# A change to a kernel

A Trainium2 kernel in Tile. Each change is traced through the code before it is run; then its result is given, and at the end why.

## The inputs

From the reference program:

~~~python
D_MODEL = 1024
BATCH = 1
SEQ = 512
DEPTH = 1
PLE_DIM = 256
ATTN_WIDTH = D_MODEL // 2
CONV_WIDTH = D_MODEL - ATTN_WIDTH
ATTN_HEAD_DIM = 64
N_ATTN_HEADS = ATTN_WIDTH // (2 * ATTN_HEAD_DIM)
ATTN_V_DIM = 2 * ATTN_HEAD_DIM
QK_COLS = N_ATTN_HEADS * 2 * ATTN_HEAD_DIM
V_COLS = N_ATTN_HEADS * ATTN_V_DIM
IN_COLS = 2 * QK_COLS + V_COLS + 2 * CONV_WIDTH
CONV_KERNEL = 31
ROPE_THETA = 10000.0
Q_BLOCK = 128
N_PEER_HEADS = 8
N_KEYS = 128
N_EXPERTS = N_KEYS * N_KEYS
PEER_TOPK = 16
PEER_QUERY_DIM = 256
PEER_HALF = PEER_QUERY_DIM // 2
PEER_CHUNK = 128
EPS = 1e-6
kernel_name = "hymba_conv_diffattn_peer_ple"
_drawn_inputs = setup_inputs
def setup_inputs(seed: int = 0) -> dict:
    key = jax.random.key(seed)
    ks = jax.random.split(key, 24)
    f32 = jnp.float32
    nrm = lambda k, shape, s: jax.random.normal(k, shape, f32) * s
    gain = lambda k, shape: 1.0 + 0.02 * jax.random.normal(k, shape, f32)
    L, D = DEPTH, D_MODEL
    return {
        "x": nrm(ks[0], (BATCH, SEQ, D), 1.0),
        "p": nrm(ks[1], (DEPTH, BATCH, SEQ, PLE_DIM), 1.0),
        "attn_norm_g": gain(ks[2], (L, D)),
        "w_in": nrm(ks[3], (L, D, IN_COLS), D ** -0.5),
        "lambda_q1": nrm(ks[4], (L, ATTN_HEAD_DIM), 0.1),
        "lambda_k1": nrm(ks[5], (L, ATTN_HEAD_DIM), 0.1),
        "lambda_q2": nrm(ks[6], (L, ATTN_HEAD_DIM), 0.1),
        "lambda_k2": nrm(ks[7], (L, ATTN_HEAD_DIM), 0.1),
        "subln_g": gain(ks[8], (L, ATTN_V_DIM)),
        "conv_w": nrm(ks[9], (L, CONV_KERNEL, CONV_WIDTH), CONV_KERNEL ** -0.5),
        "conv_b": nrm(ks[10], (L, CONV_WIDTH), 0.02),
        "conv_ln_g": gain(ks[11], (L, CONV_WIDTH)),
        "conv_ln_b": nrm(ks[12], (L, CONV_WIDTH), 0.02),
        "w_out": nrm(ks[13], (L, D, D), D ** -0.5),
        "ffn_norm_g": gain(ks[14], (L, D)),
        "peer_wq": nrm(ks[15], (L, D, N_PEER_HEADS * PEER_QUERY_DIM), D ** -0.5),
        "peer_keys": nrm(ks[16], (L, 2, N_KEYS, PEER_HALF), PEER_HALF ** -0.5),
        "peer_u": nrm(ks[17], (L, N_EXPERTS, D), D ** -0.5),
        "peer_v": nrm(ks[18], (L, N_EXPERTS, D), N_PEER_HEADS ** -0.5),
        "ple_norm_g": gain(ks[19], (L, D)),
        "ple_w_gate": nrm(ks[20], (L, D, D), D ** -0.5),
        "ple_w_proj": nrm(ks[21], (L, PLE_DIM, D), PLE_DIM ** -0.5),
        "final_norm_g": gain(ks[22], (D,)),
    }
def setup_inputs(seed=0):
    import zlib
    import numpy as np
    out = dict(_drawn_inputs(seed))
    spreads = {}
    factors = {'subln_g': 8.811,
     'conv_ln_g': 10.033,
     'conv_ln_b': 19.228,
     'ffn_norm_g': 7.935,
     'ple_norm_g': 200.0,
     'final_norm_g': 22.378}
    for name, (base, spread) in spreads.items():
        noise = np.random.default_rng([zlib.crc32(name.encode()), seed]).standard_normal(out[name].shape)
        drawn = base * np.exp(spread * noise) if base else spread * noise
        out[name] = __import__('jax').numpy.asarray(drawn.astype(out[name].dtype))
    for name, factor in factors.items():
        out[name] = (out[name] * factor).astype(out[name].dtype)
    return out
~~~

## The kernel

This version passes the check below.

~~~python
from contextlib import ExitStack
import numpy as np
import concourse.bass as bass
import concourse.tile as tile
from concourse import mybir
from concourse._compat import with_exitstack
F32 = mybir.dt.float32
F32R = mybir.dt.float32r
BF16 = mybir.dt.bfloat16
F16 = mybir.dt.float16
U32 = mybir.dt.uint32
I32 = mybir.dt.int32
AF = mybir.ActivationFunctionType
OP = mybir.AluOpType
AX = mybir.AxisListType
PSUM = bass.MemoryType.PSUM
S, D = 512, 1024
NT = S // 128
KT = D // 128
H, HD = 4, 64
TAPS = 31
NH, NK, TOPK = 8, 128, 16
HC = 2 * NH
NA = 3
TA = NA * 128
AHEAD = 24
SPILL = 16
GT = 32
NG = TA // GT
GB = 8
AQ = "sync"
GQ = "sync"
NTAP, BAT, WARM, XB = 0, 1, 12, 3
EMB0, EMBN, TAP0, TAPD = 7, 8, 4, 2
HOUT, EMB, MIX = 1, 6, 2
RATE, LATE = 1.3, 8
EVERY = 3
FIRST, STEP, PU = 12, 2, 34
ACT_EVERY = 4
GS = 16384.0
EPS = 1e-6
LAMBDA_INIT = 0.2
NEG = -3.0e38
class Stop(Exception):
    pass
def f32(ap):
    return ap.bitcast(F32)
@with_exitstack
def hymba_layer(ctx: ExitStack, tc: tile.TileContext, I, out, dbg=None, stop=None):
    nc = tc.nc
    dbg = dbg or {}
    V, A, P, T = nc.vector, nc.scalar, nc.gpsimd, nc.tensor
    def load(dst, src):
        nc.sync.dma_start(dst, src)
    def tap(name, ap):
        if name in dbg:
            nc.sync.dma_start(dbg[name], ap)
    def split(src, hi, lo):
        A.activation(hi, src, AF.Copy)
        V.tensor_tensor(lo, src, f32(hi), op=OP.subtract)
    def mm3(ps, wh, wl, xh, xl, first, last):
        T.matmul(ps, wh, xh, start=first, stop=False)
        T.matmul(ps, wh, xl, start=False, stop=False)
        T.matmul(ps, wl, xh, start=False, stop=last)
    def rsqrt(pool, v, scale, E=V):
        shape = list(v.shape)
        a, y, w = (pool.tile(shape, F32, name="rsq%d" % i, bufs=2) for i in range(3))
        V.tensor_scalar(a, v, scale, EPS, op0=OP.mult, op1=OP.add)
        V.tensor_scalar(w.bitcast(I32), a.bitcast(I32), 1, None, op0=OP.logical_shift_right)
        V.tensor_scalar(y.bitcast(I32), w.bitcast(I32), -1.0, float(0x5F3759DF), op0=OP.mult, op1=OP.add)
        for _ in range(3):
            if shape[1] == 1:
                E.scalar_tensor_tensor(w, y, a, y, op0=OP.mult, op1=OP.mult)
            else:
                E.tensor_tensor(w, y, y, op=OP.mult)
                E.tensor_tensor(w, w, a, op=OP.mult)
            E.tensor_scalar(w, w, -0.5, 1.5, op0=OP.mult, op1=OP.add)
            E.tensor_tensor(y, y, w, op=OP.mult)
        return y
    const = ctx.enter_context(tc.tile_pool(name="const", bufs=1))
    def cload(name, shape, src, pool=None):
        t = (pool or att).tile(shape, F32, name=name)
        load(t, src)
        return t
    psf = tc.alloc_tile_pool(name="psf", bufs=6, space=PSUM)
    def bank():
        return psf.tile([128, 512], F32, name="bank")
    def bank2():
        return psf.tile([128, 512], F32, name="bank2", bufs=2)
    mid = tc.alloc_tile_pool(name="mid", bufs=1)
    cH = mid.tile([128, KT, S], F32R, name="cH")
    cL = mid.tile([128, KT, S], F32R, name="cL")
    cy = mid.tile([128, 4, S], F32, name="cy")
    att = tc.alloc_tile_pool(name="att", bufs=1, side="right")
    inp = tc.alloc_tile_pool(name="inp", bufs=1)
    ones = const.tile([128, 128], F32, name="ones")
    V.memset(ones, 1.0)
    eps = const.tile([128, 1], F32, name="eps")
    V.memset(eps, EPS)
    A.activation(att.tile([128, 1], F32, name="first"), eps, AF.Identity)
    warm = bank2()
    for _ in range(WARM):
        T.matmul(warm[:, 0:128], ones, ones, start=True, stop=True)
    g1 = cload("g1", [128, KT], I["g1"])
    xTs = []
    raw0, hi0, lo0 = (inp.tile([128, KT, 128], d, name=n, bufs=b) for d, n, b in ((F32, "wraw", 3), (F32R, "whi", 2), (F32R, "wlo", 2)))
    for k in range(KT):
        if k in (0, 2):
            load(raw0[:, 2 * k:2 * k + 4], I["w_in"][16, :, 2 * k:2 * k + 4])
        xT = inp.tile([128, S], F32, name="xT", bufs=XB)
        load(xT, I["xT"][:, k])
        xTs.append(xT)
    aH = inp.tile([128, KT, S], F32R, name="aH")
    aL = inp.tile([128, KT, S], F32R, name="aL")
    for k in range(KT):
        if k in (0, 2):
            ks = slice(2 * k, 2 * k + 4)
            split(raw0[:, ks], hi0[:, ks], lo0[:, ks])
        A.activation(aH[:, k], xTs[k], AF.Identity, scale=g1[:, k:k + 1])
        V.scalar_tensor_tensor(aL[:, k], xTs[k], g1[:, k:k + 1], f32(aH[:, k]), op0=OP.mult, op1=OP.subtract)
    def weight(src, shape):
        raw = inp.tile(shape, F32, name="wraw", bufs=3)
        load(raw, src)
        hi = inp.tile(shape, F32R, name="whi", bufs=2)
        lo = inp.tile(shape, F32R, name="wlo", bufs=2)
        split(raw, hi, lo)
        return hi, lo
    def proj(i, w=None):
        hi, lo = w or weight(I["w_in"][i], [128, KT, 128])
        ps = bank()
        for k in range(KT):
            mm3(ps, hi[:, k], lo[:, k], aH[:, k], aL[:, k], k == 0, k == KT - 1)
        return ps
    PADW = TAPS - 1
    u = mid.tile([128, 4, PADW + S], F32, name="u")
    V.memset(u[:, :, 0:PADW], 0.0)
    qz = att.tile([128, H, 2, S], F32, name="qz")
    for h in range(H):
        P.memset(qz[64:128, h, 0], 0.0)
        P.memset(qz[0:64, h, 1], 0.0)
    kr = att.tile([128, H, S], F32, name="kr")
    vn = att.tile([128, NT, S], F32, name="vn")
    pgs = proj(12 + 4, (hi0, lo0))
    ident = cload("ident", [128, 128], I["ident"], const)
    iota = cload("iota", [128, 128], I["iota"].to_broadcast([128, 128]), const)
    convw = cload("convw", [128, 4, TAPS], I["convw"], mid)
    convb = cload("convb", [128, 4], I["convb"], mid)
    r1 = att.tile([128, S], F32, name="r1")
    ss = att.tile([128, NT, 2], F32, name="ss")
    for t in range(NT):
        for n in range(2):
            xt = inp.tile([128, S], F32, name="xT", bufs=XB)
            load(xt, I["x"][t * 128:t * 128 + 128, n * S:n * S + S])
            A.activation(xt, xt, AF.Square, accum_out=ss[:, t, n:n + 1])
    rn = att.tile([128, NT], F32, name="rn")
    V.tensor_tensor(rn, ss[:, :, 0], ss[:, :, 1], op=OP.add)
    rn = rsqrt(att, rn, 1.0 / D)
    rp = bank2()
    for t in range(NT):
        rb = inp.tile([128, 128], F32, name="rb", bufs=2)
        V.tensor_scalar(rb, ones, rn[:, t:t + 1], None, op0=OP.mult)
        T.matmul(rp[:, t * 128:t * 128 + 128], rb, ident, start=True, stop=True)
    A.activation(r1, rp, AF.Copy)
    for ct in range(4):
        pg = pgs if ct == 0 else proj(12 + 4 + ct)
        sg = inp.tile([128, S], F32, name="sg", bufs=2)
        V.tensor_tensor(sg, pg, r1, op=OP.mult)
        A.activation(sg, sg, AF.Sigmoid)
        pv = proj(12 + ct)
        cvr = inp.tile([128, S], F32, name="cvr", bufs=2)
        V.tensor_tensor(cvr, pv, r1, op=OP.mult)
        V.tensor_tensor(u[:, ct, PADW:], cvr, sg, op=OP.mult)
    perm = cload("perm", [128, 128], I["perm"])
    cos = cload("cos", [128, S], I["cos"])
    sin = cload("sin", [128, S], I["sin"])
    cmask = cload("cmask", [128, 128], I["cmask"])
    clng = cload("clng", [128, 4], I["clng"], mid)
    clnb = cload("clnb", [128, 4], I["clnb"], mid)
    subg = cload("subg", [128, 1], I["subg"])
    lams = cload("lams", [128, 4, HD], I["lams"].to_broadcast([128, 4, HD]))
    maskb = att.tile([128, 128], BF16, name="maskb")
    identb = att.tile([128, 128], BF16, name="identb")
    A.activation(maskb, cmask, AF.Copy)
    A.activation(identb, ident, AF.Copy)
    V.tensor_tensor(cos, cos, r1, op=OP.mult)
    V.tensor_tensor(sin, sin, r1, op=OP.mult)
    lp = att.tile([128, 2, HD], F32, name="lp")
    lam = att.tile([128, 4], F32, name="lam")
    V.tensor_tensor(lp, lams[:, 0::2], lams[:, 1::2], op=OP.mult)
    V.tensor_reduce(lam[:, 0:2], lp, axis=AX.X, op=OP.add)
    A.activation(lam[:, 0:2], lam[:, 0:2], AF.Exp)
    V.tensor_tensor(lam[:, 2:3], lam[:, 1:2], lam[:, 0:1], op=OP.subtract)
    V.tensor_scalar(lam[:, 3:4], lam[:, 2:3], -LAMBDA_INIT, None, op0=OP.add)
    nlam = lam[:, 3:4]
    V.tensor_scalar(subg, subg, 1.0 - LAMBDA_INIT, None, op0=OP.mult)
    vps = [bank() for _ in range(NT)]
    for k2 in range(KT // 2):
        hi, lo = weight(I["w_v"][k2], [128, 2, S])
        for j in range(2):
            k = 2 * k2 + j
            for t in range(NT):
                sl = slice(t * 128, t * 128 + 128)
                mm3(vps[t], aH[:, k, sl], aL[:, k, sl], hi[:, j], lo[:, j], k == 0, k == KT - 1)
    for t in range(NT):
        A.activation(vn[:, t], vps[t], AF.Identity, scale=rn[:, t:t + 1])
    def qk(h):
        for isk in range(2):
            ps = proj(4 * isk + h)
            raw = inp.tile([128, S], F32, name="qraw", bufs=2)
            A.activation(raw, ps, AF.Copy, scale=1.0 if isk else HD ** -0.5)
            pp = bank2()
            T.matmul(pp, perm, raw, start=True, stop=True)
            rot = inp.tile([128, S], F32, name="rot", bufs=2)
            V.tensor_tensor(rot, pp, sin, op=OP.mult)
            V.tensor_tensor(raw, raw, cos, op=OP.mult)
            if isk:
                V.tensor_tensor(kr[:, h], raw, rot, op=OP.add)
            else:
                for c in range(2):
                    sl = slice(c * HD, c * HD + HD)
                    V.tensor_tensor(qz[sl, h, c], raw[sl], rot[sl], op=OP.add)
    zz = att.tile([128, H, NT, 5], F32, name="zz")
    obank, un = {}, {}
    def att_scores(h, t):
        W = (t + 1) * 128
        pr = []
        for c in range(2):
            ps = bank()
            T.matmul(ps[:, :W], qz[:, h, c, t * 128:W], kr[:, h, :W], start=True, stop=False)
            T.matmul(ps[:, t * 128:W], identb, maskb, start=False, stop=True)
            nm = att.tile([128, 1], F32, name="nm", bufs=8)
            V.tensor_reduce(nm, ps[:, :W], axis=AX.X, op=OP.max, negate=True)
            p = att.tile([128, S], F32, name="p%d" % c, bufs=MIX + 2)
            A.activation(p[:, :W], ps[:, :W], AF.Exp, bias=nm, accum_out=zz[:, h, t, c:c + 1])
            pr.append(p)
        un[h, t] = pr
    def att_mix(h, t):
        W = (t + 1) * 128
        z = zz[:, h, t]
        pr = un[h, t]
        V.reciprocal(z[:, 2:4], z[:, 0:2])
        V.tensor_scalar(z[:, 4:5], z[:, 3:4], z[:, 0:1], nlam, op0=OP.mult, op1=OP.mult)
        V.scalar_tensor_tensor(pr[0][:, :W], pr[1][:, :W], z[:, 4:5], pr[0][:, :W], op0=OP.mult, op1=OP.add)
        tp = bank()
        for kb in range(t + 1):
            T.transpose(tp[:, kb * 128:kb * 128 + 128], pr[0][:, kb * 128:kb * 128 + 128], ident)
        aT = att.tile([128, S], F32, name="aT", bufs=2)
        A.activation(aT[:, :W], tp[:, :W], AF.Copy)
        un[h, t] = aT
    def att_value(h, t):
        if t == 0:
            obank[h] = bank2()
        aT = un.pop((h, t))
        for kb in range(t + 1):
            T.matmul(obank[h][:, t * 128:t * 128 + 128], aT[:, kb * 128:kb * 128 + 128],
                     vn[:, kb, h * 128:h * 128 + 128], start=kb == 0, stop=kb == t)
        if t == NT - 1:
            sub_norm(h)
    ob = {}
    def sub_norm(h):
        osb = att.tile([128, NT, 128], F32, name="osb", bufs=2)
        of = att.tile([128, NT], F32, name="of", bufs=2)
        for t in range(NT):
            A.activation(osb[:, t], obank[h][:, t * 128:t * 128 + 128], AF.Square, scale=zz[:, h, t, 2:3], accum_out=of[:, t:t + 1])
        if h < H - 1:
            of = rsqrt(att, of, 1.0 / 128, P)
        else:
            A.activation(of, of, AF.Sqrt, bias=eps, scale=1.0 / 128)
            V.reciprocal(of, of)
        V.tensor_tensor(of, of, zz[:, h, :, 2], op=OP.mult)
        V.tensor_tensor(osb, obank[h].rearrange("p (t v) -> p t v", t=NT), of[:, :, None].to_broadcast([128, NT, 128]), op=OP.mult)
        ob[h] = osb
    def head_out(h):
        tp = bank()
        for t in range(NT):
            T.transpose(tp[:, t * 128:t * 128 + 128], ob[h][:, t], ident)
        A.activation(cH[:, h], tp, AF.Identity, scale=subg)
        V.scalar_tensor_tensor(cL[:, h], tp, subg, f32(cH[:, h]), op0=OP.mult, op1=OP.subtract)
    emb = []
    def embed_load():
        pv, wv = (I[i].rearrange("(k p) n -> p k n", p=128) for i in ("pT", "wp"))
        for src in (pv, wv[:, :, 0:512], wv[:, :, 512:]):
            emb.append(inp.tile([128, KT, 128], F32, name="wraw", bufs=3).rearrange("p (k a) c -> p k (a c)", k=2))
            load(emb[-1], src)
    ed = tc.dram_tile([NT, 128, D], F32, name="e_spill")
    def embed(t, n):
        ps = bank()
        for k in range(2):
            T.matmul(ps, emb[0][:, k, t * 128:t * 128 + 128], emb[1 + n][:, k], start=k == 0, stop=k == 1)
        es = inp.tile([128, S], F32, name="cvr", bufs=2)
        A.activation(es, ps, AF.Copy)
        load(ed[t, :, n * 512:n * 512 + 512], es)
    cps = {}
    def taps(ct):
        if NTAP:
            cps[ct] = bank()
            for j in range(TAPS - NTAP, TAPS):
                dg = inp.tile([128, 128], F32, name="dg", bufs=4)
                A.activation(dg, ident, AF.Copy, scale=convw[:, ct, j:j + 1])
                T.matmul(cps[ct], dg, u[:, ct, j:j + S], start=j == TAPS - NTAP, stop=j == TAPS - 1)
    units = [(h, t) for h in range(H) for t in range(NT)]
    emb_at = list(range(EMB0, EMB0 + EMBN))
    tap_at = list(range(TAP0, TAP0 + 4 * TAPD, TAPD))
    qk(0)
    qk(1)
    for i in range(len(units) + MIX + 1):
        if i < len(units):
            h, t = units[i]
            att_scores(h, t)
            if t == 1 and h + 2 < H:
                qk(h + 2)
        if 0 <= i - MIX < len(units):
            att_mix(*units[i - MIX])
        if 0 <= i - MIX - 1:
            h, t = units[i - MIX - 1]
            att_value(h, t)
            if t == HOUT and h > 0:
                head_out(h - 1)
        if i == EMB:
            embed_load()
        if i in tap_at:
            taps(tap_at.index(i))
        if i in emb_at:
            embed(*divmod(emb_at.index(i), 2))
    for i in range(len(emb_at), 8):
        embed(*divmod(i, 2))
    head_out(H - 1)
    tap("kr", kr)
    tap("vn", vn)
    inp.release()
    att.release()
    wop = tc.alloc_tile_pool(name="wop", bufs=1, reuse_waits="tile")
    woH, woL = [], []
    for k in range(KT):
        raw = wop.tile([128, D], F32, name="woraw", bufs=2)
        load(raw, I["w_out"][k * 128:(k + 1) * 128])
        woH.append(wop.tile([128, D], F32R, name="woH%d" % k))
        woL.append(wop.tile([128, D], F32R, name="woL%d" % k))
        split(raw, woH[k], woL[k])
    for ct in range(4):
        V.tensor_scalar(cy[:, ct], u[:, ct, 0:S], convw[:, ct, 0:1], convb[:, ct:ct + 1], op0=OP.mult, op1=OP.add)
        for j in range(1, TAPS - NTAP):
            V.scalar_tensor_tensor(cy[:, ct], u[:, ct, j:j + S], convw[:, ct, j:j + 1], cy[:, ct], op0=OP.mult, op1=OP.add)
        if NTAP:
            V.tensor_tensor(cy[:, ct], cy[:, ct], cps[ct], op=OP.add)
    tap("cy", cy)
    mean = bank2()
    for ct in range(4):
        T.matmul(mean, ones, cy[:, ct], start=ct == 0, stop=ct == 3)
    mu = wop.tile([128, S], F32, name="mu")
    A.activation(mu, mean, AF.Copy, scale=1.0 / 512)
    var = bank2()
    for ct in range(4):
        V.tensor_tensor(cy[:, ct], cy[:, ct], mu, op=OP.subtract)
        sq = wop.tile([128, S], F32, name="csq", bufs=2)
        A.activation(sq, cy[:, ct], AF.Square)
        T.matmul(var, ones, sq, start=ct == 0, stop=ct == 3)
    A.activation(mu, var, AF.Sqrt, bias=eps, scale=1.0 / 512)
    V.reciprocal(mu, mu)
    for ct in range(4):
        V.tensor_tensor(cy[:, ct], cy[:, ct], mu, op=OP.mult)
        A.activation(cy[:, ct], cy[:, ct], AF.Silu, scale=clng[:, ct:ct + 1], bias=clnb[:, ct:ct + 1])
        split(cy[:, ct], cH[:, H + ct], cL[:, H + ct])
    hd = tc.dram_tile([NT, 128, D], F32, name="h1_spill")
    ad = tc.dram_tile([SPILL, 128, TA], F32, name="a_spill")
    gd = tc.dram_tile([NG, 128, NK, GT], F32, name="g_spill")
    mB = const.tile([128, D], F32, name="mB")
    bidx = const.tile([128, NH * TOPK], U32, name="bidx")
    bgate = const.tile([128, NH * TOPK], F32, name="bgate")
    mhl = tc.alloc_tile_pool(name="mhl", bufs=1, side="right", reuse_waits="tile")
    mTH = mhl.tile([128, KT, S], F32R, name="mTH")
    mTL = mhl.tile([128, KT, S], F32R, name="mTL")
    op = tc.alloc_tile_pool(name="op", bufs=2, reuse_waits="tile")
    fg = op.tile([128, D], F32, name="fg", bufs=1)
    load(fg, I["fg"].to_broadcast([128, D]))
    pss = {}
    def outp(t, n, k0, k1):
        if k0 == 0:
            pss[t, n] = bank()
        sl = slice(t * 128, t * 128 + 128)
        ns = slice(n * 512, n * 512 + 512)
        for k in range(k0, k1):
            mm3(pss[t, n], cH[:, k, sl], cL[:, k, sl], woH[k][:, ns], woL[k][:, ns], k == 0, k == KT - 1)
    ms = {}
    def norm2(t):
        sl = slice(t * 128, t * 128 + 128)
        xt = op.tile([128, D], F32, name="xt")
        load(xt, I["x"][sl])
        h1 = op.tile([128, D], F32, name="h1")
        for n in range(2):
            ns = slice(n * 512, n * 512 + 512)
            V.tensor_tensor(h1[:, ns], pss[t, n], xt[:, ns], op=OP.add)
        load(hd[t], h1)
        rs = op.tile([128, 2], F32, name="rs")
        for n in range(2):
            ns = slice(n * 512, n * 512 + 512)
            A.activation(xt[:, ns], h1[:, ns], AF.Square, accum_out=rs[:, n:n + 1])
        V.tensor_tensor(rs[:, 0:1], rs[:, 0:1], rs[:, 1:2], op=OP.add)
        inv = rsqrt(op, rs[:, 0:1], 1.0 / D)
        ms[t] = mB if t == NA else op.tile([128, D], F32, name="m")
        for n in range(2):
            ns = slice(n * 512, n * 512 + 512)
            V.scalar_tensor_tensor(ms[t][:, ns], h1[:, ns], inv, fg[:, ns], op0=OP.mult, op1=OP.mult)
    def turn(t):
        sl = slice(t * 128, t * 128 + 128)
        for g in range(2):
            tp = bank2()
            for j in range(4):
                k = 4 * g + j
                T.transpose(tp[:, j * 128:j * 128 + 128], ms[t][:, k * 128:k * 128 + 128], ident)
            tv = tp.rearrange("p (k t) -> p k t", k=4)
            ks = slice(4 * g, 4 * g + 4)
            A.activation(mTH[:, ks, sl], tv, AF.Copy)
            V.tensor_tensor(mTL[:, ks, sl], tv, f32(mTH[:, ks, sl]), op=OP.subtract)
    for k0, k1 in ((0, H - 1), (H - 1, H)):
        for t in range(NA):
            for n in range(2):
                outp(t, n, k0, k1)
    for t in range(NA):
        for n in range(2):
            outp(t, n, H, KT)
        norm2(t)
    tap("cH", f32(cH))
    for n in range(2):
        outp(NA, n, 0, KT)
    for t in range(NA):
        turn(t)
    norm2(NA)
    turn(NA)
    tap("mTH", f32(mTH))
    tap("mTL", f32(mTL))
    tap("mB", mB)
    op.release()
    wop.release()
    mid.release()
    psf.release()
    if stop == "front":
        return mhl.release()
    psu = ctx.enter_context(tc.tile_pool(name="psu", bufs=2, space=PSUM, reuse_waits="tile"))
    psr = tc.alloc_tile_pool(name="psr", bufs=6, space=PSUM, reuse_waits="tile")
    def rbank():
        return psr.tile([128, 512], F32, name="rbank")
    gap = tc.alloc_tile_pool(name="gap", bufs=AHEAD, reuse_waits="tile")
    rbp = tc.alloc_tile_pool(name="rbp", bufs=1, side="right", reuse_waits="tile")
    urp = tc.alloc_tile_pool(name="urp", bufs=2, side="right", reuse_waits="tile")
    rt = tc.alloc_tile_pool(name="rt", bufs=1, reuse_waits="tile")
    wqp = tc.alloc_tile_pool(name="wqp", bufs=2, reuse_waits="tile")
    keysT = wqp.tile([128, 2, NK], F32, name="keysT", bufs=1)
    load(keysT, I["keysT"])
    def store(pool, n):
        return (pool.tile([128, n, NH, 2, TOPK], F32, name="sv"), pool.tile([128, n, NH, 2, TOPK], U32, name="si"),
                pool.tile([128, n, NH, TOPK], F32, name="cs"), pool.tile([128, n, NH, TOPK], U32, name="ci"))
    setA, setB = store(rt, NA), store(rbp, 1)
    sB = rbp.tile([128, NH, 2, NK], F32, name="sB")
    jrep = rbp.tile([128, TOPK, 128], F16, name="jrep")
    A.activation(jrep, iota[:, 0:TOPK, None].to_broadcast([128, TOPK, 128]), AF.Copy)
    ne1 = rt.tile([128, NA, 128], F32, name="ne1")
    e1T = rt.tile([128, NA, 128], F16, name="e1T")
    e2T = rt.tile([128, NA, 128], F16, name="e2T")
    gTH = rt.tile([128, NA, 128], F16, name="gTH")
    gTL = rt.tile([128, NA, 128], F16, name="gTL")
    irep = rt.tile([128, 128, 2], F16, name="irep")
    A.activation(irep, iota[:, :, None].to_broadcast([128, 128, 2]), AF.Copy)
    def top16(src, vals, idx, n):
        scr = rbp.tile([128, 128], F32, name="tscr", bufs=2)
        V.max(vals[:, 0:8], src)
        V.max_index(idx[:, 0:8], vals[:, 0:8], src)
        V.match_replace(scr[:, :n], vals[:, 0:8], src, NEG)
        V.max(vals[:, 8:16], scr[:, :n])
        V.max_index(idx[:, 8:16], vals[:, 8:16], scr[:, :n])
    NC0, NCAND = 4 * TOPK, 4 * TOPK + 12 * 4
    def pairs(st, t, h):
        sv, si, cs, ci = st
        cand = rbp.tile([128, NCAND], F32, name="cand", bufs=2)
        V.tensor_tensor(cand[:, 0:NC0].rearrange("p (a b) -> p a b", a=4), sv[:, t, h, 0, 0:4][:, :, None].to_broadcast([128, 4, TOPK]),
                        sv[:, t, h, 1][:, None, :].to_broadcast([128, 4, TOPK]), op=OP.add)
        V.tensor_tensor(cand[:, NC0:].rearrange("p (a b) -> p a b", a=12), sv[:, t, h, 0, 4:TOPK][:, :, None].to_broadcast([128, 12, 4]),
                        sv[:, t, h, 1, 0:4][:, None, :].to_broadcast([128, 12, 4]), op=OP.add)
        top16(cand, cs[:, t, h], ci[:, t, h], NCAND)
    def decode(st, t):
        sv, si, cs, ci = st
        ef = rbp.tile([128, 3, NH * TOPK], F32, name="ef")
        s16 = rbp.tile([128, 2, TOPK, NH], F16, name="s16")
        V.tensor_copy(s16, si[:, t].rearrange("p h c j -> p c j h"))
        late, fa, fb = (rbp.tile([128, TOPK, NH], F32, name="dc%d" % i) for i in range(3))
        iu = rbp.tile([128, NH, TOPK], U32, name="iu")
        iv = iu.rearrange("p h k -> p k h")
        V.tensor_scalar(late, ci[:, t].rearrange("p h k -> p k h"), float(NC0), None, op0=OP.is_ge)
        for c in range(2):
            if c == 0:
                V.tensor_scalar(iu, ci[:, t], 4, None, op0=OP.logical_shift_right)
                V.tensor_copy(fa, iv)
                V.tensor_scalar(iu, ci[:, t], 2, None, op0=OP.logical_shift_right)
                V.scalar_tensor_tensor(fb, iv, -12.0, fa, op0=OP.add, op1=OP.subtract)
            else:
                V.tensor_scalar(iu, ci[:, t], 15, None, op0=OP.bitwise_and)
                V.tensor_copy(fa, iv)
                V.tensor_scalar(iu, ci[:, t], 3, None, op0=OP.bitwise_and)
                V.tensor_tensor(fb, iv, fa, op=OP.subtract)
            V.tensor_tensor(fb, fb, late, op=OP.mult)
            fi = rbp.tile([128, TOPK, NH], F16, name="fi")
            V.tensor_tensor(fi, fa, fb, op=OP.add)
            eq = rbp.tile([128, TOPK, TOPK, NH], F16, name="eq")
            ev = eq.rearrange("p j k h -> p j (k h)")
            V.tensor_tensor(ev, jrep, fi.rearrange("p k h -> p (k h)")[:, None, :].to_broadcast([128, TOPK, 128]), op=OP.is_equal)
            V.tensor_tensor(eq, eq, s16[:, c][:, :, None, :].to_broadcast([128, TOPK, TOPK, NH]), op=OP.mult)
            for n in (8, 4, 2):
                V.tensor_tensor(ev[:, 0:n], ev[:, 0:n], ev[:, n:2 * n], op=OP.add)
            V.tensor_tensor(ef[:, c], ev[:, 0], ev[:, 1], op=OP.add)
        gt = rbp.tile([128, NH, TOPK], F32, name="gts")
        V.tensor_tensor(gt, cs[:, t], cs[:, t, :, 0:1].to_broadcast([128, NH, TOPK]), op=OP.subtract)
        A.activation(gt, gt, AF.Exp)
        gs = rbp.tile([128, NH], F32, name="gs")
        V.tensor_reduce(gs, gt, axis=AX.X, op=OP.add)
        V.reciprocal(gs, gs)
        V.tensor_tensor(ef[:, 2].rearrange("p (k h) -> p h k", h=NH), gt, gs[:, :, None].to_broadcast([128, NH, TOPK]), op=OP.mult)
        return ef
    def decodeA(t):
        ef = decode(setA, t)
        tp = rbank()
        for c in range(3):
            T.transpose(tp[:, c * 128:c * 128 + 128], ef[:, c], ident)
        A.activation(ne1[:, t], tp[:, 0:128], AF.Copy, scale=-1.0)
        A.activation(e1T[:, t], tp[:, 0:128], AF.Copy)
        A.activation(e2T[:, t], tp[:, 128:256], AF.Copy)
        A.activation(gTH[:, t], tp[:, 256:384], AF.Copy, scale=GS)
        V.scalar_tensor_tensor(gTL[:, t], tp[:, 256:384], GS, gTH[:, t], op0=OP.mult, op1=OP.subtract)
    def routeB():
        for h in range(NH):
            for c in range(2):
                top16(sB[:, h, c], setB[0][:, 0, h, c], setB[1][:, 0, h, c], 128)
            pairs(setB, 0, h)
        ef = decode(setB, 0)
        V.tensor_copy(bgate, ef[:, 2])
        V.scalar_tensor_tensor(ef[:, 0], ef[:, 0], float(NK), ef[:, 1], op0=OP.mult, op1=OP.add)
        return ef[:, 0]
    ga = {}
    spilled = {AHEAD + EVERY * i + EVERY - 1: i for i in range(SPILL)}
    first = list(range(AHEAD)) + list(spilled)
    def up(c):
        raw = urp.tile([128, KT, 128], F32, name="uraw", bufs=3)
        load(raw, I["ut"][c])
        hi = urp.tile([128, KT, 128], F32R, name="uhi")
        lo = urp.tile([128, KT, 128], F32R, name="ulo")
        A.activation(hi, raw, AF.Copy)
        (P if c in first[:PU] else V).tensor_tensor(lo, raw, f32(hi), op=OP.subtract)
        ps = psu.tile([128, 512], F32, name="ups")
        for k in range(KT):
            mm3(ps[:, :TA], hi[:, k], lo[:, k], mTH[:, k, :TA], mTL[:, k, :TA], k == 0, k == KT - 1)
        if c in spilled:
            av = urp.tile([128, TA], F32, name="av")
            A.activation(av, ps[:, :TA], AF.Gelu)
            getattr(nc, AQ).dma_start(ad[spilled[c]], av)
        else:
            ga[c] = gap.tile([128, TA], F32, name="ga")
            A.activation(ga[c], ps[:, :TA], AF.Gelu)
    for h in range(NH):
        for c in range(2):
            raw = wqp.tile([128, KT, 128], F32, name="qraw", bufs=3)
            load(raw, I["wq"][2 * h + c])
            hi = wqp.tile([128, KT, 128], F32R, name="qhi")
            lo = wqp.tile([128, KT, 128], F32R, name="qlo")
            A.activation(hi, raw, AF.Copy)
            P.tensor_tensor(lo, raw, f32(hi), op=OP.subtract)
            ps = rbank()
            for k in range(KT):
                mm3(ps, hi[:, k], lo[:, k], mTH[:, k], mTL[:, k], k == 0, k == KT - 1)
            qT = wqp.tile([128, S], F32, name="qT")
            A.activation(qT, ps, AF.Copy)
            sp = rbank()
            for t in range(NT):
                T.matmul(sp[:, t * 128:t * 128 + 128], qT[:, t * 128:t * 128 + 128], keysT[:, c], start=True, stop=True)
            A.activation(sB[:, h, c], sp[:, NA * 128:], AF.Copy)
            for t in range(NA):
                top16(sp[:, t * 128:t * 128 + 128], setA[0][:, t, h, c], setA[1][:, t, h, c], 128)
        for t in range(NA):
            pairs(setA, t, h)
    wqp.release()
    gst = tc.alloc_tile_pool(name="gst", bufs=2, reuse_waits="tile")
    for c in first[:FIRST]:
        up(c)
    nu = FIRST
    for t in range(NA):
        decodeA(t)
        for b in range(128 // GT):
            stage = gst.tile([128, NK, GT], F32, name="stage")
            for g in range(GT // GB):
                tk = b * GT + g * GB
                if g % STEP == 0 and nu < len(first):
                    up(first[nu])
                    nu += 1
                sh = [128, GB // 2, 128, 2]
                def pairwise(v):
                    return v[:, t, tk:tk + GB].rearrange("p (g i) -> p g i", i=2)[:, :, None, :].to_broadcast(sh)
                it = irep[:, None].to_broadcast(sh)
                if g % ACT_EVERY == ACT_EVERY - 1:
                    ab = gst.tile([128, GB, 128], F16, name="ab", bufs=1)
                    for j in range(GB):
                        A.activation(ab[:, j], iota, AF.Abs, bias=ne1[:, t, tk + j:tk + j + 1])
                    o1 = gst.tile([128, GB, 128], F16, name="o1a", bufs=1)
                    A.activation(o1, ab, AF.Relu, bias=ones[:, 0:1], scale=-1.0)
                    pick1 = [o1[:, j] for j in range(GB)]
                else:
                    o1 = gst.tile(sh, F16, name="o1v")
                    V.tensor_tensor(o1, it, pairwise(e1T), op=OP.is_equal)
                    pick1 = [o1[:, j // 2, :, j % 2] for j in range(GB)]
                eq = gst.tile(sh, F16, name="eq2", bufs=1)
                o2 = gst.tile([128, 2] + sh[1:], F16, name="o2")
                V.tensor_tensor(eq, it, pairwise(e2T), op=OP.is_equal)
                V.tensor_tensor(o2[:, 0], eq, pairwise(gTH), op=OP.mult)
                V.tensor_tensor(o2[:, 1], eq, pairwise(gTL), op=OP.mult)
                for q in range(GB // 4):
                    gb = rbank()
                    for j in range(4):
                        jj = 4 * q + j
                        for i in range(2):
                            T.matmul(gb[:, j * 128:j * 128 + 128], o2[:, i, jj // 2, :, jj % 2], pick1[jj], start=i == 0, stop=i == 1)
                    t0 = g * GB + 4 * q
                    A.activation(stage[:, :, t0:t0 + 4].rearrange("p e t -> p t e"),
                                 gb.rearrange("p (t e) -> p t e", t=4), AF.Copy, scale=1.0 / GS)
            getattr(nc, GQ).dma_start(gd[t * (128 // GT) + b], stage)
    gst.release()
    rt.release()
    psr.release()
    psy = tc.alloc_tile_pool(name="psy", bufs=1, space=PSUM, reuse_waits="tile")
    def ahead(c):
        if c in spilled:
            ga[c] = gap.tile([128, TA], F32, name="ga")
            load(ga[c], ad[spilled[c]])
        else:
            up(c)
    for c in first[nu:]:
        up(c)
    eB = routeB()
    tap("bgate", bgate)
    gp = tc.alloc_tile_pool(name="gp", bufs=1, reuse_waits="tile")
    ex = tc.alloc_tile_pool(name="ex", bufs=2, reuse_waits="tile")
    xr = tc.alloc_tile_pool(name="xr", bufs=2, reuse_waits="tile")
    y = [[psy.tile([128, 512], F32, name="y%d%d" % (t, n)) for n in range(2)] for t in range(NA)]
    ba = gp.tile([128, NH * TOPK], F32, name="ba")
    bh = gp.tile([128, NH * TOPK], F32, name="bh")
    acc = gp.tile([128, D], F32, name="acc")
    gt = {}
    def down_prep(c):
        if c % 4 == 0:
            gt[c // 4] = xr.tile([128, NG, 4, GT], F32, name="gt")
            load(gt[c // 4], gd[:, :, c:c + 4, :].rearrange("g p c t -> p g c t"))
        raw = xr.tile([128, D], F32, name="vraw", bufs=3)
        load(raw, I["v"][c * 128:c * 128 + 128])
        hi = ex.tile([128, D], F32R, name="vhi")
        lo = ex.tile([128, D], F32R, name="vlo")
        split(raw, hi, lo)
        hf = xr.tile([128, TA], F32, name="hf")
        hH = ex.tile([128, TA], F32R, name="hH")
        hL = ex.tile([128, TA], F32R, name="hL")
        V.tensor_tensor(hf.rearrange("p (g t) -> p g t", g=NG), ga.pop(c).rearrange("p (g t) -> p g t", g=NG), gt[c // 4][:, :, c % 4], op=OP.mult)
        split(hf, hH, hL)
        return hi, lo, hH, hL
    def down(c, t, hi, lo, hH, hL):
        sl = slice(t * 128, t * 128 + 128)
        for w, x, l in ((hH, hi, False), (hH, lo, False), (hL, hi, True)):
            for n in range(2):
                T.matmul(y[t][n], w[:, sl], x[:, n * 512:n * 512 + 512], start=c == 0 and w is hH and x is hi,
                         stop=c == NK - 1 and l)
    def new_row():
        return gp.tile([128, D], F32, name="row", bufs=4)
    def sparse(i):
        j = i % 128
        row = new_row()
        P.indirect_dma_start(out=row, out_offset=None, in_=I["u"] if i < 128 else I["v"],
                             in_offset=bass.IndirectOffsetOnAxis(ap=bidx[:, j:j + 1], axis=0))
        if i < 128:
            scr = gp.tile([128, D], F32, name="scr")
            tc.keep_in_program_order(V.scalar_tensor_tensor(scr, row, 1.0, mB, op0=OP.mult, op1=OP.mult, accum_out=ba[:, j:j + 1]))
            if j % 32 == 31:
                js = slice(j - 31, j + 1)
                A.activation(bh[:, js], ba[:, js], AF.Gelu)
                V.tensor_tensor(bh[:, js], bh[:, js], bgate[:, js], op=OP.mult)
        elif j == 0:
            V.tensor_scalar(acc, row, bh[:, 0:1], None, op0=OP.mult)
        else:
            tc.keep_in_program_order(V.scalar_tensor_tensor(acc, row, bh[:, j:j + 1], acc, op0=OP.mult, op1=OP.add))
    def ple(t, h2, pool, pbank):
        n_ = pool.tile([128, D], F32, name="n", bufs=1)
        rs = gp.tile([128, 3], F32, name="rs2", bufs=2)
        A.activation(n_, h2, AF.Square, accum_out=rs[:, 0:1])
        V.scalar_tensor_tensor(n_, h2, rsqrt(gp, rs[:, 0:1], 1.0 / D), pg, op0=OP.mult, op1=OP.mult)
        yield
        nH, nL = (pool.tile([128, KT, 128], F32R, name=i) for i in ("nH", "nL"))
        for g in range(2):
            tp = pbank()
            for j in range(4):
                k = 4 * g + j
                T.transpose(tp[:, j * 128:j * 128 + 128], n_[:, k * 128:k * 128 + 128], ident)
            split(tp.rearrange("p (k t) -> p k t", k=4), nH[:, 4 * g:4 * g + 4], nL[:, 4 * g:4 * g + 4])
        et = pool.tile([128, D], F32, name="et", bufs=1)
        load(et, ed[t])
        yield
        for n in range(2):
            ns = slice(n * 512, n * 512 + 512)
            gps = pbank()
            for k in range(KT):
                mm3(gps, nH[:, k], nL[:, k], wgH[:, k, ns], wgL[:, k, ns], k == 0, k == KT - 1)
            sg = pool.tile([128, 512], F32, name="sg", bufs=1)
            A.activation(sg, gps, AF.Sigmoid)
            V.tensor_tensor(sg, sg, et[:, ns], op=OP.mult)
            V.tensor_tensor(h2[:, ns], h2[:, ns], sg, op=OP.add)
            A.activation(et[:, ns], h2[:, ns], AF.Square, accum_out=rs[:, 1 + n:2 + n])
            yield
        V.tensor_tensor(rs[:, 1:2], rs[:, 1:2], rs[:, 2:3], op=OP.add)
        inv = rsqrt(gp, rs[:, 1:2], 1.0 / D)
        for n in range(2):
            ns = slice(n * 512, n * 512 + 512)
            V.scalar_tensor_tensor(h2[:, ns], h2[:, ns], inv, fin[:, ns], op0=OP.mult, op1=OP.mult)
            load(out[t * 128:t * 128 + 128, ns], h2[:, ns])
        yield
    nxt = 0
    NU = NK - AHEAD
    def sched(c):
        return RATE * (c + 1 + sum(n not in spilled for n in range(AHEAD, AHEAD + min(c + 1, NU)))) - LATE
    def ups():
        return psu.tile([128, 512], F32, name="ups")
    h2 = [None] * NT
    for c in range(NK):
        if c < NU:
            ahead(AHEAD + c)
        parts = down_prep(c)
        if c == BAT:
            tc.keep_in_program_order(V.tensor_copy(bidx, eB))
        if c < NK - 2:
            for t in range(NA):
                down(c, t, *parts)
        elif c == NK - 2:
            last = parts
        while nxt < 256 and nxt < sched(c):
            sparse(nxt)
            nxt += 1
        if c == NU - 1:
            urp.release()
            rbp.release()
            mhl.release()
            tw = tc.alloc_tile_pool(name="tw", bufs=1, side="right", reuse_waits="tile")
            wgH = tw.tile([128, KT, D], F32R, name="wgH")
            wgL = tw.tile([128, KT, D], F32R, name="wgL")
            pg = tw.tile([128, D], F32, name="pg")
            load(pg, I["pg"].to_broadcast([128, D]))
            fin = tw.tile([128, D], F32, name="fin")
            load(fin, I["fin"].to_broadcast([128, D]))
        if NU <= c < NU + 2 * KT and (c - NU) % 2 == 0:
            k = (c - NU) // 2
            raw = tw.tile([128, D], F32, name="et")
            load(raw, I["wg"][k * 128:(k + 1) * 128])
            split(raw, wgH[:, k], wgL[:, k])
        if c == NU + 12:
            assert nxt == 256
            h1 = new_row()
            load(h1, hd[NA])
            V.tensor_tensor(acc, acc, h1, op=OP.add)
            tap("h2_3", acc)
            gB = ple(NA, acc, tw, ups)
            next(gB)
            for t in range(NA):
                h2[t] = new_row()
                load(h2[t], hd[t])
        if c == NU + 14:
            next(gB)
    xr.release()
    tl = tc.alloc_tile_pool(name="tl", bufs=2, reuse_waits="tile")
    gens = []
    for t in range(NA):
        down(NK - 2, t, *last)
        down(NK - 1, t, *parts)
        for n in range(2):
            ns = slice(n * 512, n * 512 + 512)
            V.tensor_tensor(h2[t][:, ns], h2[t][:, ns], y[t][n], op=OP.add)
        tap("h2_%d" % t, h2[t])
        gens.append(ple(t, h2[t], tl, ups))
    next(gens[0])
    for g in gB:
        pass
    for i in range(11):
        for t in range(NA):
            if i >= 2 * t:
                next(gens[t], None)
    tl.release()
    ex.release()
    gp.release()
    psy.release()
    gap.release()
    tw.release()
def _arrays(a):
    c = np.ascontiguousarray
    w = a["w_in"][0].reshape(KT, 128, 2560)
    t = {
        "x": c(a["x"][0]),
        "xT": c(a["x"][0].T.reshape(KT, 128, S).transpose(1, 0, 2)),
        "w_in": c(w.reshape(KT, 128, 20, 128).transpose(2, 1, 0, 3)),
        "w_v": c(w[:, :, 1024:1536].reshape(KT // 2, 2, 128, S).transpose(0, 2, 1, 3)),
        "g1": c(a["attn_norm_g"][0].reshape(KT, 128).T),
        "lams": c(np.stack([a["lambda_q1"][0], a["lambda_k1"][0], a["lambda_q2"][0], a["lambda_k2"][0]])[None]),
        "subg": c(a["subln_g"][0][:, None]),
        "convw": c(a["conv_w"][0].T.reshape(4, 128, TAPS).transpose(1, 0, 2)),
        "convb": c(a["conv_b"][0].reshape(4, 128).T),
        "clng": c(a["conv_ln_g"][0].reshape(4, 128).T),
        "clnb": c(a["conv_ln_b"][0].reshape(4, 128).T),
        "w_out": c(a["w_out"][0]),
        "fg": c(a["ffn_norm_g"]),
        "wq": c(a["peer_wq"][0].reshape(KT, 128, HC, 128).transpose(2, 1, 0, 3)),
        "keysT": c(a["peer_keys"][0].transpose(2, 0, 1)),
        "u": c(a["peer_u"][0]),
        "ut": c(a["peer_u"][0].reshape(NK, 128, KT, 128).transpose(0, 3, 2, 1)),
        "v": c(a["peer_v"][0]),
        "pg": c(a["ple_norm_g"]),
        "wg": c(a["ple_w_gate"][0]),
        "wp": c(a["ple_w_proj"][0]),
        "pT": c(a["p"][0, 0].T),
        "fin": c(a["final_norm_g"][None]),
    }
    f = np.float32
    inv = (f(1.0) / f(10000.0) ** (np.arange(32, dtype=f) * f(2.0) / f(HD))).astype(f)
    ang = np.arange(S, dtype=f)[:, None] * inv[None]
    cs, sn = np.cos(ang).T.astype(f), np.sin(ang).T.astype(f)
    t["cos"] = c(np.concatenate([cs] * 4))
    t["sin"] = c(np.concatenate([-sn, sn] * 2))
    i = np.arange(128)
    t["perm"] = (i[:, None] == (i[None] ^ 32)).astype(f)
    t["ident"] = np.eye(128, dtype=f)
    t["iota"] = i[None].astype(f)
    t["cmask"] = np.where(i[None] <= i[:, None], f(0), f(NEG)).astype(f)
    return t
def kernel(**inputs):
    import concourse.bacc as bacc
    from concourse.bass_utils import run_bass_kernel_spmd
    nc = bacc.Bacc("TRN2", target_bir_lowering=False, num_devices=1)
    arrays = _arrays({k: np.asarray(v) for k, v in inputs.items()})
    I = {k: nc.dram_tensor("in_%s" % k, v.shape, F32, kind="ExternalInput").ap() for k, v in arrays.items()}
    out = nc.dram_tensor("out_0_dram", (S, D), F32, kind="ExternalOutput").ap()
    with tile.TileContext(nc) as tc:
        hymba_layer(tc, I, out)
    r = run_bass_kernel_spmd(nc, [{"in_%s" % k: v for k, v in arrays.items()}], core_ids=[0])
    return r.results[0]["out_0_dram"].reshape(1, S, D)
~~~

## The check

Each version is built for the chip and then run in the instruction-level simulator with its race detector on. The run must end, and the outputs must be finite and agree with the reference within bounds. A version can fail by a data race, a semaphore race, a deadlock, NaN or inf, wrong values, a read of memory that it has not written, or a refusal by the build. The simulator fills memory that was never written with NaN and refuses most reads of bytes that still belong to an earlier tile. Tile gives a tile its slot at its first write; tiles of one tag take their slots in the order in which the code first writes them, while other ready work may be reordered; a deadlock over slots is found when the kernel is built.

## Change 1, to the kernel above

~~~diff
--- before.py
+++ after.py
@@ -33,7 +33,7 @@
 NTAP, BAT, WARM, XB = 0, 1, 12, 3
 EMB0, EMBN, TAP0, TAPD = 7, 8, 4, 2
 HOUT, EMB, MIX = 1, 6, 2
-RATE, LATE = 1.3, 8
+RATE, LATE = 1.4, 12
 EVERY = 3
 FIRST, STEP, PU = 12, 2, 34
 ACT_EVERY = 4
@@ -682,7 +682,7 @@
             tc.keep_in_program_order(V.scalar_tensor_tensor(acc, row, bh[:, j:j + 1], acc, op0=OP.mult, op1=OP.add))
     def ple(t, h2, pool, pbank):
         n_ = pool.tile([128, D], F32, name="n", bufs=1)
-        rs = gp.tile([128, 3], F32, name="rs2", bufs=2)
+        rs = gp.tile([128, 4], F32, name="rs2", bufs=2)
         A.activation(n_, h2, AF.Square, accum_out=rs[:, 0:1])
         V.scalar_tensor_tensor(n_, h2, rsqrt(gp, rs[:, 0:1], 1.0 / D), pg, op0=OP.mult, op1=OP.mult)
         yield
@@ -696,22 +696,31 @@
         et = pool.tile([128, D], F32, name="et", bufs=1)
         load(et, ed[t])
         yield
-        for n in range(2):
-            ns = slice(n * 512, n * 512 + 512)
-            gps = pbank()
+        end = t == NA - 1
+        cuts = (0, 512, 768, 1024) if end else (0, 512, 1024)
+        for n in range(len(cuts) - 1):
+            ns = slice(cuts[n], cuts[n + 1])
+            gps = pbank()[:, 0:cuts[n + 1] - cuts[n]]
             for k in range(KT):
                 mm3(gps, nH[:, k], nL[:, k], wgH[:, k, ns], wgL[:, k, ns], k == 0, k == KT - 1)
-            sg = pool.tile([128, 512], F32, name="sg", bufs=1)
+            sg = pool.tile([128, 512], F32, name="sg", bufs=1)[:, 0:cuts[n + 1] - cuts[n]]
             A.activation(sg, gps, AF.Sigmoid)
             V.tensor_tensor(sg, sg, et[:, ns], op=OP.mult)
             V.tensor_tensor(h2[:, ns], h2[:, ns], sg, op=OP.add)
             A.activation(et[:, ns], h2[:, ns], AF.Square, accum_out=rs[:, 1 + n:2 + n])
+            if end:
+                V.tensor_tensor(n_[:, ns], h2[:, ns], fin[:, ns], op=OP.mult)
+            if n > 0:
+                V.tensor_tensor(rs[:, 1 + n:2 + n], rs[:, 1 + n:2 + n], rs[:, n:n + 1], op=OP.add)
             yield
-        V.tensor_tensor(rs[:, 1:2], rs[:, 1:2], rs[:, 2:3], op=OP.add)
-        inv = rsqrt(gp, rs[:, 1:2], 1.0 / D)
+        inv = rsqrt(gp, rs[:, n + 1:n + 2], 1.0 / D)
+        if end:
+            V.tensor_scalar(h2[:, 0:512], n_[:, 0:512], inv, None, op0=OP.mult)
+            A.activation(h2[:, 512:], n_[:, 512:], AF.Copy, scale=inv)
         for n in range(2):
             ns = slice(n * 512, n * 512 + 512)
-            V.scalar_tensor_tensor(h2[:, ns], h2[:, ns], inv, fin[:, ns], op0=OP.mult, op1=OP.mult)
+            if not end:
+                V.scalar_tensor_tensor(h2[:, ns], h2[:, ns], inv, fin[:, ns], op0=OP.mult, op1=OP.mult)
             load(out[t * 128:t * 128 + 128, ns], h2[:, ns])
         yield
     nxt = 0
~~~

### Trace

**Step 1. The hunks.**
- `RATE, LATE = 1.4, 12` alters `sched(c)`, so it decides how many `sparse` calls follow each trip. These touch tags `row`, `scr` and the tiles `ba`, `bh`, `acc`.
- `rs` (tag `rs2`, pool `gp`) grows from 3 to 4 columns.
- In `ple`, `cuts` splits the gate product of t = 2 into widths 512, 256, 256. Tags `ups` and `sg` are sliced, and `n_` receives `h2*fin`. The running sum of squares moves into the loop.
- The tail takes `inv` from `rs[:, n + 1:n + 2]`. For t = 2 it scales halves of `n_` into `h2` on Vector and Scalar.

**Step 2. Does `assert nxt == 256` hold?** `NU` = 128 - 24 = 104, so the assertion runs at c = 116. `spilled` has 16 keys, 26, 29, ..., 71, all inside 24..127, which leaves 88 unspilled. `sched(116)` = 1.4·(117 + 88) - 12 = 275. The while loop runs before the assertion in that trip, so nxt is 256. The count is in fact reached earlier: c = 103 gives 1.4·192 - 12 = 256.8.

**Step 3. Does the first `sparse` precede the index copy?** `bidx` is written at c = 1. The schedule by hand:
- c = 0: 2.8 - 12, negative.
- c = 1: 5.6 - 12, negative.
- c = 2 (26 is spilled): 7 - 12, negative.
- c = 3: 9.8 - 12, negative.
- c = 4: 12.6 - 12 = 0.6, so `sparse(0)` is issued here.

The copy is three trips earlier in code, and Tile's read-after-write tracking on `bidx` orders the gather after it. `bgate` comes from `routeB`, before the loop.

**Step 4. Can the faster pace strand a `row` slot?** A middle trip adds about 1.4·2 = 2.8 calls. Each call writes one row and consumes it with the next Vector instruction on it. The kept program order is the code order of i, the same as the slot order, so row i + 4 waits only for consumer i. `bh` for columns 0..127 is complete at i = 127, before i = 128 reads it. At c = 116 four new rows are taken (`h1`, `h2[0..2]`). Every sparse row has a consumer earlier in code, so four slots suffice.

**Step 5. Is every index of `rs` inside the tile and written?** For t = 2, n runs 0, 1, 2 and `accum_out=rs[:, 1 + n:2 + n]` writes columns 1, 2, 3; the width of 4 holds column 3. The sum at n = 1 makes column 2 = c2 + c1. At n = 2, column 3 = c3 + that sum. Each column was written by its own Square just before. For the other t, n ends at 1, so column 2 is the total. `inv` reads column n + 1, which is 3 or 2, and n is still the loop's last value since the `range(2)` loop comes after. The sum is right in both cases, and the in-place add reads and writes the same elements. The growth is 4 bytes per partition in the tile, from 12 to 16, inside the 32 bytes to which each of the two slots is padded.

**Step 6. Do the cuts cover the row and fit the banks?** The ranges 0:512, 512:768 and 768:1024 are disjoint and complete. Each trip takes a fresh `ups` tile, padded to its own bank, and slices its first 512 or 256 columns. `mm3` starts with `start=True` at k = 0 and stops at k = 7; no second group shares that bank. The operands `wgH[:, k, ns]` and `gps` both have 256 columns, under the 512 limit. `sg`, `et[:, ns]`, `h2[:, ns]` and `fin[:, ns]` match at 256. Is it harmful that the unsliced tile is not kept? `embed_load` likewise keeps only a view, yet the firmer ground is that Tile's release depends on the recorded accessors.

**Step 7. Is `n_` free to be overwritten?** For t = 2, `n_` was read by the eight transposes in the second advance. `V.tensor_tensor(n_[:, ns], ...)` comes in the third, and the write-after-read is tracked. The tag `n` has one buffer in `tl`, and the longer life matters only if another tile wants it afterwards. `gens[1]` writes its `n` at i = 2 and finishes with it at i = 3; `gens[2]` writes at i = 4 and is the last. `gB` uses `tw`, and with t = 3 it has `end` false. No claimant waits.

**Step 8. Does the extra yield leave the last output unstored?** `gens[2]` is advanced at i = 4..10, seven times. Its yields are norm, transposes, n = 0, 1, 2, and final: six. The stores come before the sixth, at i = 9. `gens[0]` and `gens[1]` still need five.

**Step 9. Do the single-buffer tags interlock?** `gens[1]` uses `et` from i = 3 to its fourth advance at i = 5; `gens[2]` takes `et` at i = 5, after t = 1 in that trip. `sg` passes from t = 1 at i = 5 to t = 2 at i = 6. For `rs2` with two slots, `gB` is exhausted before i = 0, `gens[0]` finishes at i = 3, and `gens[2]` starts at i = 4 beside `gens[1]`. `rsq1`, holding `inv`, is used right after it is formed, with no later call. No claim points backwards.

**Step 10. Are the tail's operands legal and complete?** `V.tensor_scalar(h2[:, 0:512], n_[:, 0:512], inv, None, ...)` has an fp32 [128, 1] scalar. `A.activation(..., AF.Copy, scale=inv)` uses a pointer scale with Copy; the only printed Copy of that form sits under `if NTAP`, which is dead here. The Trainium skill, ScalarE: Activation LUTs, says scale may be a per-partition [128, 1] pointer, and its accumulator-hazard warning is met because Tile places a wait on `inv`. Whether the builder treats Copy specially with a pointer scale is not printed. All of `n_` was written by the three cuts, and both halves of `h2` are written before `load(out...)`. Earlier readers of `h2`, the Square and the `fin` product, are tracked.

**Step 11. Are the values kept?** The result is (h2·fin)·inv instead of (h2·inv)·fin. These differ by fp32 rounding only, with no overflow at gains near 22.

**Step 12. Weighing.** Counts, slots, columns and stores all close. The riskiest new access is the Scalar read of `n_[:, 512:]` with `scale=inv`; the writes `V.tensor_tensor(n_[:, ns], h2[:, ns], fin[:, ns], op=OP.mult)` at n = 1 and 2 close its data. A builder objection to Copy with a pointer scale is the small remaining doubt. The forecast is a pass.

Verdict before the run: it passes the check (chance of passing: 91 in 100).

### Result

The version passed the check.

## Why change 1 passed

A near version deadlocked:

~~~text
DeadlockException: Deadlock detected!
Tile n_15011 (needed by I-15013, InstActivation from kernel.py::686) is waiting for a slot of tag 'n' (without tag= or offset=, a tile's tag is its name) of pool 'tl' (bufs=1); all of that tag's slots are held by n_14829.
Tile et_15165 (needed by I-15166, InstDMACopy from kernel.py::54) is waiting for a slot of tag 'et' (without tag= or offset=, a tile's tag is its name) of pool 'tl' (bufs=1); all of that tag's slots are held by et_15065.
If the tiles on a line above must be live at the same time, raise bufs= for their tag or give some of them another tag.
  line 842, in kernel: with tile.TileContext(nc) as tc:
~~~

From that version to this one:

~~~diff
--- before.py
+++ after.py
@@ -697,5 +697,6 @@
         load(et, ed[t])
         yield
-        cuts = (0, 512, 1024) if t != NA - 1 else (0, 512, 768, 1024)
+        end = t == NA - 1
+        cuts = (0, 512, 768, 1024) if end else (0, 512, 1024)
         for n in range(len(cuts) - 1):
             ns = slice(cuts[n], cuts[n + 1])
@@ -708,13 +709,17 @@
             V.tensor_tensor(h2[:, ns], h2[:, ns], sg, op=OP.add)
             A.activation(et[:, ns], h2[:, ns], AF.Square, accum_out=rs[:, 1 + n:2 + n])
-            V.tensor_tensor(n_[:, ns], h2[:, ns], fin[:, ns], op=OP.mult)
+            if end:
+                V.tensor_tensor(n_[:, ns], h2[:, ns], fin[:, ns], op=OP.mult)
             if n > 0:
                 V.tensor_tensor(rs[:, 1 + n:2 + n], rs[:, 1 + n:2 + n], rs[:, n:n + 1], op=OP.add)
             yield
         inv = rsqrt(gp, rs[:, n + 1:n + 2], 1.0 / D)
-        V.tensor_scalar(h2[:, 0:512], n_[:, 0:512], inv, None, op0=OP.mult)
-        A.activation(h2[:, 512:], n_[:, 512:], AF.Copy, scale=inv)
+        if end:
+            V.tensor_scalar(h2[:, 0:512], n_[:, 0:512], inv, None, op0=OP.mult)
+            A.activation(h2[:, 512:], n_[:, 512:], AF.Copy, scale=inv)
         for n in range(2):
             ns = slice(n * 512, n * 512 + 512)
+            if not end:
+                V.scalar_tensor_tensor(h2[:, ns], h2[:, ns], inv, fin[:, ns], op0=OP.mult, op1=OP.mult)
             load(out[t * 128:t * 128 + 128, ns], h2[:, ns])
         yield
~~~

The delicate place is tag `n` of pool `tl`, one slot, shared by three interleaved generators. In the near version `n_` of every t received `h2*fin` and was read again in its final step. `gens[0]` makes that read at i = 3, but `gens[1]` first writes its own `n` at i = 2. The message shows that claim: n_15011, needed by an InstActivation, waits for the slot held by n_14829, likely t = 1 behind t = 0.

Reordering could not free the slot, likely because the final step of t = 0 needs `rsqrt(gp, ...)` tiles. Tiles of one tag are first written in code order, and those of t = 1's norm come earlier, behind the blocked activation. The message names no `rsq` tag. The `et` line is likely t = 2 behind t = 1, a consequence.

Here `if end:` limits both the `fin` product and the late reads to t = 2. For t = 0 and 1 the last readers of `n_` are the transposes, at i = 0 and i = 3, before the next claims at i = 2 and i = 4. The tile of t = 2 lives long, but no later tile claims the slot. The rule comes from the message and the stated slot order.

The trace in hindsight. Step 7 decided it, with step 9 for the other tags. Its trips recount correctly: t = 1 writes `n` at i = 2 and transposes at i = 3, t = 2 writes at i = 4. Step 7 did not name the `rsq` order that makes an overlong `n_` fatal. Step 10 is false in "its accumulator-hazard warning": the Trainium skill's VectorE: DVE Perf Modes page has that warning, for a producer and consumer on one engine, while `inv` goes from Vector to Scalar. The counts hold: `sched(103)` = 256.8, `sched(116)` = 275, `sched(4)` = 0.6. The result settles, for this builder and simulator, the doubt over `AF.Copy` with `scale=inv`; behaviour on a chip is not run.

To carry over. When a change lengthens the life of a one-slot tile inside interleaved generators, compare its last reader with the next generator's first write, and check whether that reader needs slots of another tag that the blocked generator must take first.
